# A change to a kernel

A Trainium2 kernel in raw Bass. Each change is traced through the code before it is run; then its result is given, and at the end why.

## The inputs

From the reference program:

~~~python
D_MODEL = 1024
BATCH = 1
SEQ = 1024
DEPTH = 1
GLA_HEADS = 4
GLA_DK = 64
GLA_DV = 128
GLA_QK_WIDTH = GLA_HEADS * GLA_DK
GLA_WIDTH = GLA_HEADS * GLA_DV
GATE_RANK = 16
GATE_NORMALIZER = 16.0
CHUNK = 64
CONV_WIDTH = D_MODEL // 2
CONV_GROUPS = 8
CONV_K = 3
MIX_WIDTH = GLA_WIDTH + CONV_WIDTH
D_FF = int(math.ceil(8 * D_MODEL / 3 / 256) * 256)
NORM_EPS = 1e-6
COL_Q = GLA_QK_WIDTH
COL_K = GLA_QK_WIDTH
COL_V = GLA_WIDTH
COL_G = GLA_WIDTH
COL_A = GATE_RANK
COL_CB = CONV_WIDTH
COL_CC = CONV_WIDTH
COL_CH = CONV_WIDTH
IN_COLS = COL_Q + COL_K + COL_V + COL_G + COL_A + COL_CB + COL_CC + COL_CH
CHUNK_2 = 128
A_WIDTH = D_MODEL
A_GROUPS = 8
A_GROUP_DIM = A_WIDTH // A_GROUPS
N_HEADS = 16
HEAD_DIM = 64
B_WIDTH = N_HEADS * HEAD_DIM
DILATED_PATTERNS = ((128, 1), (512, 4), (2048, 16))
BLOCK = 128
N_BRANCHES = 2
EPS = 1e-6
NEG_INF = -1e30
IN_COLS_2 = 3 * A_WIDTH + 4 * B_WIDTH + N_BRANCHES * D_MODEL
_drawn_inputs = setup_inputs
def setup_inputs(seed=0):
    out = dict(first_inputs(seed))
    for name, value in second_inputs(seed + 1).items():
        if name != "x":
            out[name + "_2"] = value
    return out
def setup_inputs(seed=0):
    import zlib
    import numpy as np
    out = dict(_drawn_inputs(seed))
    spreads = {}
    factors = {'b_gate': 8.0,
     'gla_norm_g': 6.447,
     'norm2_g': 4.673,
     'norm_f_g': 2.711,
     'b_s_2': 8.289,
     'g_v_2': 24.472}
    for name, (base, spread) in spreads.items():
        noise = np.random.default_rng([zlib.crc32(name.encode()), seed]).standard_normal(out[name].shape)
        drawn = base * np.exp(spread * noise) if base else spread * noise
        out[name] = __import__('jax').numpy.asarray(drawn.astype(out[name].dtype))
    for name, factor in factors.items():
        out[name] = (out[name] * factor).astype(out[name].dtype)
    return out
~~~

## The kernel

This version passes the check below. Parts that the changes do not touch are left out, as marked.

~~~python
import concourse.bass as bass
from concourse import mybir
from contextlib import ExitStack
import numpy as np
P = 128
D = 1024
S = 1024
KT = D // P
HALF = 512
EPS = 1e-6
GLA_HEADS, DK, DV, CHUNK, RANK = 4, 64, 128, 64, 16
NCH = S // CHUNK
NBLK = S // P
D_FF = 2816
HEADS, DH = 16, 64
PAIRS = HEADS // 2
U_A = 0
U_Q, U_K, U_V, U_G = 1, 3, 5, 9
U_CONV = 13
U_OUT = 25
FFN = [(33, 8, 49), (57, 8, 73), (81, 6, 93)]
U_AV = 101
U_QKV = 109
U_AU = 133
U_ATT = 141
U_PA, U_PB, U_WO = 173, 181, 189
UNITS = 197
V_G1, V_BG, V_GN, V_CW, V_G2, V_GF, V_H2, V_GV, V_FIN, V_SL = 0, 8, 10, 11, 23, 31, 39, 47, 55, 63
# ... lines 29 to 32 left out
    def plus(self, n):
        return Unit(self.c + n, self.reg, self.a)
# ... lines 35 to 37 left out
    def count(self, n=0):
        return self.c + n if self.reg is None else self.reg * self.a + (self.c + n)
# ... lines 40 to 45 left out
    def count(self, per, k):
        k += per * self.off
        return k if self.reg is None else self.reg * per + k
    def unit(self, m):
        c = U_ATT + 4 * self.off + m
        return Unit(c) if self.reg is None else Unit(c, self.reg, 4)
# ... lines 52 to 68 left out
ACT_STEPS = [
    "O p0 k p1 w p2 p3 e0 p4 e1 a p5 e2 p6 e3 d p7",
    "v0 v1 O e0 w p0 e1 p1 a e2 p2 d e3 p3 q",
# ... lines 72 to 85 stand in the diff
AT_KV = (10, 11)
AT_SCORES = (12, 14, 16, 18)
# ... lines 88 to 93 stand in the diff
    ALU = mybir.AluOpType
    ACT = mybir.ActivationFunctionType
    ctx = ExitStack()
    with ctx:
        at = {}
        top = (nc.sbuf_base + 63) // 64 * 64
        def place(name, cols, dt=f32, offset=None, rows=P):
            nonlocal top
            shape = [rows] + (list(cols) if isinstance(cols, (list, tuple)) else [cols])
            size = 4 * int(np.prod(shape[1:]))
            if offset is None:
                offset, top = top, top + (size + 63) // 64 * 64
            at[name] = offset
            return nc.alloc_sbuf_tensor_at(name, shape, dt, offset=offset)
        XH = place("x_hi", [KT, S], f32r)
        XL = place("x_lo", [KT, S], f32r)
        WR = place("w_raw", [2, KT, P])
        WH = place("w_hi", [2, KT, P], f32r)
        WL = place("w_lo", [2, KT, P], f32r)
        VEC = place("vectors", VECS)
        IDN = place("identity", P)
        ONES = place("ones", P)
        R = place("rstd", S)
        GG = place("gain_product", KT)
        DEC = place("chunk_decay", [2, NCH])
        STAT = place("softmax_stats", [4, 4])
        WGU = place("gate_up_w", 2 * P, rows=RANK)
        XR = place("residual", [KT, S])
        WK = place("work", [20, S])
        wk, xr = at["work"], at["residual"]
        TMP = 16
        MH = place("m_hi", [8, S], f32r, wk)
        ML = place("m_lo", [8, S], f32r, wk + 8 * 4 * S)
        VTOK = place("gla_v_tokens", [NBLK, GLA_HEADS * DV], f32, xr)
        KS = place("gla_k_s", [2, S], f32, xr + 4 * 4096)
        SC = place("gla_scores", [2, NBLK, P], f32, xr + 4 * 4096)
        KTOK = place("gla_k_tokens", [NBLK, GLA_HEADS * DK], f32, xr + 6 * 4096)
        ST = place("gla_states", [2, NCH, DV], f32, wk + U_V * 4096)
        ZE, ZZ, ZB = ([WK[:, c + j] for j in range(2)] for c in (13, 15, 17))
        RESET, GSQ, GT = WK[:, 19], WK[:, 18], WK[:, 19]
        MIXED = [XR[:, 6], XR[:, 7], WK[:, U_V], WK[:, U_V + 1], WK[:, 13], WK[:, 14], WK[:, 15], WK[:, 19]]
        Q2 = place("att_q", S, f32, xr)
        K2 = place("att_k", S, f32, xr + 4096)
        VT = place("att_v", S, f32, xr + 8192)
        QS = place("att_q_split", S, f32r, xr + 12288)
# ... lines 139 to 156 stand in the diff
        PD = psum("dense", [P, 2, S])
        PA = psum("aux", [P, 4, HALF])
# ... lines 159 to 161 left out
        d_ya, d_yb = dram("kept_ya", KT), dram("kept_yb", KT)
        d_ga, d_gb = dram("kept_ga", KT), dram("kept_gb", KT)
        def sem(name):
            return ctx.enter_context(nc.semaphore(name))
        x_in = [sem(f"x_in{k}") for k in range(KT)]
        vec_in, tab_in, gat_in = sem("vec_in"), sem("tab_in"), sem("gat_in")
        consts = sem("consts")
        w_raw = [sem("w_raw0"), sem("w_raw1")]
        w_hi, w_lo, mm_done, evac = sem("w_hi"), sem("w_lo"), sem("mm_done"), sem("evac")
        xh, x_ready = sem("xh"), sem("x_ready")
        sq, acc, ss, rr, rs = sem("sq"), sem("acc"), sem("ss"), sem("rr"), sem("rs")
        xr_scaled = sem("xr_scaled")
        cv, conv_out = sem("dve_step"), sem("conv_out")
        s_t, m_t, mh, m_ready = sem("silu_done"), sem("m_t"), sem("mh"), sem("m_ready")
        z_mm, z_abs, z_add, ga, gd = sem("z_mm"), sem("z_abs"), sem("z_add"), sem("gla_act"), sem("gla_dve")
# ... lines 177 to 179 left out
        g_silu, g_out = sem("g_silu"), sem("g_out")
        av_t, av_g, avn, v_tp, v_tc, mix_mm, mixed = (sem(n) for n in
            ("av_t", "av_g", "avn", "v_tp", "v_tc", "mix_mm", "mixed"))
        w_sel = sem("w_sel")
        sp_x, sp_mx, sp_t = sem("sp_x"), sem("sp_mx"), [sem("sp_t0"), sem("sp_t1")]
        au_g, mx_upd = sem("au_g"), sem("mx_upd")
        q_in, k_in, v_in, mx_in = sem("q_in"), sem("k_in"), sem("v_in"), sem("mx_in")
        q_hi, k_hi, q_lo, k_lo, bias = sem("q_hi"), sem("k_hi"), sem("q_lo"), sem("k_lo"), sem("bias")
        vt_tp, v_hi, v_lo = sem("vt_tp"), sem("v_hi"), sem("v_lo")
        s_ready, ttr, ex, rl, pn = sem("s_ready"), sem("ttr"), sem("ex"), sem("rl"), sem("pn")
        t_ready, ph, pl, pv, o_half, yh = (sem(n) for n in ("t_ready", "ph", "pl", "pv", "o_half", "yh"))
        g_act, ya_up, yb_up = sem("gate_act"), sem("ya_up"), sem("yb_up")
# ... lines 192 to 197 stand in the diff
        def vec(c, n=1):
            return VEC[:, c:c + n]
# ... lines 200 to 206 stand in the diff
            stage(first, 0, head=False)
            stage(first, 1, before=(first, 0))
            with engine.Fori(0, PAIRS - 1) as j:
                now, following = Pair(0, j), Pair(1, j)
                stage(now, 2, before=(now, 1), done=(now, 0))
                stage(now, 3, before=(now, 2), done=(now, 1))
                stage(following, 0, before=(now, 3), done=(now, 2))
                stage(following, 1, before=(following, 0), done=(now, 3))
            stage(final, 2, before=(final, 1), done=(final, 0))
            stage(final, 3, before=(final, 2), done=(final, 1), head=False)
        @block.sync
        def _(sp):
# ... lines 219 to 223 left out
            def loads(c, n):
                if n >= 2:
                    with sp.Fori(0, n // 2) as i:
                        load(Unit(c, i, 2))
                        load(Unit(c + 1, i, 2))
                if n % 2:
                    load(Unit(c + n - 1))
            sp.dma_start(VEC[:], vecs).then_inc(vec_in, 16)
            for k in range(KT):
                sp.dma_start(XR[:, k], xT[k]).then_inc(x_in[k], 16)
                if k < 2:
                    load(Unit(k))
            sp.dma_start(WGU[:], gate_up).then_inc(tab_in, 16)
# ... lines 237 to 259 stand in the diff
                    sp.wait_ge(k_lo, 2 * j + h)
                for t, sm, c in ((Q2, q_in, 0), (K2, k_in, 1)):
                    src = d_qkv[3 * j + c, h * DH:(h + 1) * DH, :]
                    sp.dma_start(t[0:DH], src).then_inc(sm, 16)
                    sp.dma_start(t[DH:P], src).then_inc(sm, 16)
            def load_v(j, first):
                if not first:
                    sp.wait_ge(vt_tp, 2 * j)
                sp.dma_start(VT[:], d_qkv[3 * j + 2]).then_inc(v_in, 16)
# ... lines 269 to 276 stand in the diff
                load(Unit(U_ATT + 2, j, 4))
                load(Unit(U_ATT + 3, j, 4))
# ... lines 279 to 281 left out
                load(Unit(U_ATT + 4, j, 4))
                load(Unit(U_ATT + 5, j, 4))
# ... lines 284 to 289 stand in the diff
                nonlocal n
                if n >= 2:
                    sp.wait_ge(*used[n - 2])
# ... lines 293 to 303 stand in the diff
            for k in range(KT):
                fetch(d_yb[k], m_ready, 22 + k + 1)
# ... lines 306 to 319 left out
        def _(pool):
            def split(u):
                pool.wait_ge(w_hi, u.count(1))
                pool.tensor_tensor(WL[:, u.slot], WR[:, u.slot], WH[:, u.slot].bitcast(f32),
                                   ALU.subtract).then_inc(w_lo, 1)
            def splits(c, n):
                if n >= 2:
                    with pool.Fori(0, n // 2) as i:
                        split(Unit(c, i, 2))
                        split(Unit(c + 1, i, 2))
                if n % 2:
                    split(Unit(c + n - 1))
# ... lines 332 to 349 left out
            splits(U_OUT + 2, U_AV + 4 - U_OUT - 2)
            pool.wait_ge(gat_in, 32)
# ... lines 352 to 358 stand in the diff
                pe.wait_ge(w_hi, u.count(1))
                pe.wait_ge(w_lo, u.count(1))
                if u.c >= 2:
                    pe.wait_ge(evac, u.count(-1))
                for t in range(2):
                    dst = PD[:, u.slot, t * HALF:(t + 1) * HALF]
                    for k in range(nk):
# ... lines 366 to 374 stand in the diff
                            between(t * nk + k)
            def units(c, n, **kw):
                if n >= 2:
                    with pe.Fori(0, n // 2) as i:
                        unit(Unit(c, i, 2), **kw)
                        unit(Unit(c + 1, i, 2), **kw)
                if n % 2:
                    unit(Unit(c + n - 1), **kw)
            def column_sums(count, src, bank=0):
                pe.wait_ge(acc, count)
                for t in range(2):
                    last = pe.matmul(PA[:, bank + t], ONES[:], src[:, t * HALF:(t + 1) * HALF],
                                     start=True, stop=True)
                last.then_inc(ss, 1)
# ... lines 389 to 459 left out
            for u in range(1, U_OUT):
# ... lines 461 to 468 left out
                    norm_sums(AT_NORM.index(u))
                if u in AT_SCORES:
# ... lines 471 to 491 stand in the diff
            units(U_QKV + 2, 4)
            def gating_transposes(g):
                pe.wait_ge(avn, g + 1)
                if g:
                    pe.wait_ge(v_tc, 2 * g)
                for b in range(NBLK):
                    last = pe.transpose(PA[:, b // 4, b % 4 * P:(b % 4 + 1) * P],
# ... lines 499 to 509 stand in the diff
                for b in range(NBLK):
                    last = pe.matmul(PA[:, 2 + b // 4, b % 4 * P:(b % 4 + 1) * P],
# ... lines 512 to 518 stand in the diff
                    pe.wait_ge(v_in, pair.count(16, 16))
                for b in range(4):
                    last = pe.transpose(PA[:, q, b * P:(b + 1) * P],
                                        VT[:, (4 * q + b) * P:(4 * q + b + 1) * P], IDN[:])
                last.then_inc(vt_tp, 1)
# ... lines 524 to 563 left out
            def stage(pair, m, before=None, **have):
                def between(g):
                    for kind, n in steps(PE_STEPS[m % 2][g], before=bool(before), first=m == 0):
# ... lines 567 to 570 left out
                        elif kind == "o":
                            weigh_v(*before, n)
                        else:
# ... lines 574 to 582 stand in the diff
            unit(Unit(U_WO), ready=(x_ready, 40))
            units(U_WO + 1, 7)
            column_sums(SQ_END + 8, WK[:, 0])
        @block.scalar
        def _(act):
            def split(u):
                if u.reg is None and u.c >= UNITS:
                    return
                act.wait_ge(w_raw[u.slot], u.turn(16, 1))
                if u.c >= 2:
                    act.wait_ge(mm_done, u.count(-1))
                act.copy(WH[:, u.slot], WR[:, u.slot]).then_inc(w_hi, 1)
            def splits(c, n):
                if n >= 2:
                    with act.Fori(0, n // 2) as i:
                        split(Unit(c, i, 2))
                        split(Unit(c + 1, i, 2))
                if n % 2:
                    split(Unit(c + n - 1))
# ... lines 602 to 617 left out
            for u in range(1, U_OUT):
# ... lines 619 to 655 left out
                if u in AT_O:
                    h = AT_O.index(u)
                    act.wait_ge(o_mm, h + 1)
                    act.copy(MIXED[h], one(PA[:, 2:4])).then_inc(o_cp, 1)
                    act.wait_ge(o_cp, h + 1)
# ... lines 661 to 685 stand in the diff
                    split(u.plus(2))
                    act.wait_ge(evac, u.count(1))
                    act.activation(WK[:, TMP + 1], WK[:, TMP], ACT.Silu).then_inc(s_t, 1)
                    split(u.plus(3))
                    act.wait_ge(m_t, i + (8 * n + 1))
                    act.copy(MH[:, i], WK[:, TMP + 3]).then_inc(mh, 1)
                if n < 2:
                    splits(down + 2, 8)
                else:
# ... lines 695 to 705 stand in the diff
            for k in range(KT):
                split(Unit(U_AV + k + 2))
                act.wait_ge(evac, U_AV + k + 1)
# ... lines 709 to 713 left out
            def keep(u, t):
                act.wait_ge(evac, u.count(1))
                act.dma_start(d_qkv[u.count(-U_QKV)], WK[:, 12 + t]).then_inc(sp_t[t], 16)
            def keeps(c, n):
                with act.Fori(0, n // 2) as i:
                    for s in range(2):
                        u = Unit(c + s, i, 2)
                        split(u.plus(2))
                        keep(u, s)
# ... lines 723 to 725 left out
            for g in range(KT):
                if g >= 2:
                    act.wait_ge(mix_mm, g - 1)
# ... lines 729 to 735 stand in the diff
                split(u.plus(2))
                act.wait_ge(evac, u.count(1))
# ... lines 738 to 749 stand in the diff
                act.wait_ge(ttr, pair.count(24, steps_before(m) + (b + 1) * (sb + 1)))
# ... lines 751 to 753 left out
            def p_hi(pair, m, k):
                base, sb = steps_before(m), m % 2
                lo = max(0, k - 4 * sb) * P
                bank = k % 2 if sb else 1
                act.wait_ge(t_ready, pair.count(24, base + k + 1))
                if k >= 2:
                    act.wait_ge(pv, pair.count(24, base + k - 1))
                act.copy(PH[:, k % 2, lo:HALF], PA[:, bank, lo:HALF]).then_inc(ph, 1)
            def o_part(pair, m):
                act.wait_ge(pv, pair.count(24, steps_before(m) + 4 + 4 * (m % 2)))
                act.copy(OT[0:DH], PA[DH:P, 3]).then_inc(o_half, 1)
            def gate(pair, m):
# ... lines 766 to 768 left out
                dst = (WK[:, 14], SBG[:], GAB[:, 0], GAB[:, 1])[m]
                act.wait_ge(evac, u.count(1))
                act.activation(dst, WK[:, 12 + u.slot], ACT.Tanh, scale=0.5).then_inc(g_act, 1)
            def store(pair, m):
                if m == 0:
                    act.wait_ge(ya_up, pair.count(1, 1))
                    act.dma_start(d_ya[pair.index()], MXL[:]).then_inc(sp_ya, 16)
                elif m >= 2:
                    act.wait_ge(g_act, pair.count(4, m + 1))
                    act.dma_start((d_ga, d_gb)[m - 2][pair.index()], GAB[:, m - 2]).then_inc(sp_t[m - 2], 16)
            def store_y(pair):
# ... lines 780 to 785 stand in the diff
                    elif kind == "p":
                        p_hi(*before, n)
# ... lines 788 to 801 left out
                    elif kind == "v" and m == 1:
                        if n == 0 and done:
                            act.wait_ge(pv, pair.count(24, 0))
# ... lines 805 to 829 stand in the diff
                if k == 0:
# ... lines 831 to 837 stand in the diff
                act.wait_ge(m1, k + 1)
                hi_part(k, XR[:, k], 0.5)
# ... lines 840 to 848 left out
        def _(dve):
            def lo_part(k, src, n, scale=None, H=XH, L=XL, made=xh, ready=x_ready):
                dve.wait_ge(made, n)
                if scale is None:
                    dve.tensor_tensor(L[:, k], src, H[:, k].bitcast(f32), ALU.subtract).then_inc(ready, 1)
                else:
                    dve.scalar_tensor_tensor(L[:, k], src, scale, H[:, k].bitcast(f32),
                                             ALU.mult, ALU.subtract).then_inc(ready, 1)
# ... lines 857 to 876 left out
            def scaled(u, dst):
                dve.wait_ge(mm_done, u.count(1))
                return dve.tensor_tensor(dst, PD[:, u.slot], R[:], ALU.mult).then_inc(evac, 1)
# ... lines 880 to 948 left out
            for u in range(U_OUT):
# ... lines 950 to 968 left out
                else:
                    O = MIXED[4 + c]
# ... lines 971 to 979 left out
                if u in AT_SCORES:
# ... lines 981 to 999 stand in the diff
                    scaled(u, WK[:, TMP])
                    scaled(u.plus(1), WK[:, TMP + 2])
                    dve.wait_ge(evac, u.count(2))
                    dve.wait_ge(s_t, i + (8 * n + 1))
                    dve.tensor_tensor(WK[:, TMP + 3], WK[:, TMP + 1], WK[:, TMP + 2], ALU.mult).then_inc(m_t, 1)
                    dve.wait_ge(mh, i + (8 * n + 1))
                    dve.tensor_tensor(ML[:, i], WK[:, TMP + 3], MH[:, i].bitcast(f32), ALU.subtract
                                      ).then_inc(m_ready, 1)
# ... lines 1008 to 1013 stand in the diff
                            dst = WK[:, TMP + 2 + t]
                            if k == 0:
                                dve.tensor_copy(dst, WK[:, TMP + t]).then_inc(acc, 1)
# ... lines 1017 to 1026 stand in the diff
            dve.wait_ge(rr, 3)
            chain(dve.scalar_tensor_tensor(V_, one(PA[:, 2:4]), 1.0 / D, U_, ALU.mult, ALU.mult))
            chain(dve.tensor_scalar(V_, V_, EPS, None, ALU.add))
            chain(dve.reciprocal(V_, V_))
            dve.tensor_tensor(V_, V_, U_, ALU.mult).then_inc(rr, 1)
# ... lines 1032 to 1039 left out
            def keep(u, first=False):
                if not first:
                    dve.wait_ge(sp_t[u.slot ^ 1], (u.plus(-U_QKV)).turn(16, 0))
                scaled(u, WK[:, 12 + (u.slot ^ 1)])
# ... lines 1044 to 1050 left out
            dve.wait_ge(rs, 5)
            for g in range(KT):
# ... lines 1053 to 1075 stand in the diff
            def head_q(pair, h):
                dve.wait_ge(q_hi, pair.count(2, h + 1))
                dve.scalar_tensor_tensor(QS[DH:P], Q2[DH:P], DH ** -0.5, QS[DH:P].bitcast(f32),
                                         ALU.mult, ALU.subtract).then_inc(q_lo, 1)
# ... lines 1080 to 1085 stand in the diff
                b, c = i - 4 * sb, c0 // HALF
                bank = 0 if sb and n % 2 else 2
# ... lines 1088 to 1107 left out
            def p_lo(pair, m, k):
                base, sb = steps_before(m), m % 2
                lo = max(0, k - 4 * sb) * P
                bank = k % 2 if sb else 1
                dve.wait_ge(ph, pair.count(24, base + k + 1))
                dve.tensor_tensor(PL[:, k % 2, lo:HALF], PA[:, bank, lo:HALF],
                                  PH[:, k % 2, lo:HALF].bitcast(f32), ALU.subtract).then_inc(pl, 1)
            def o_out(pair, m):
                h, sb = m // 2, m % 2
                dve.wait_ge(o_half, pair.count(4, m + 1))
                if m == 0:
# ... lines 1119 to 1140 stand in the diff
                    elif kind == "n":
                        normed(pair, m, n)
                    elif kind == "l":
# ... lines 1144 to 1152 stand in the diff
                        head_q(*after(pair, m))
                    elif kind == "k":
                        head_k(pair, m // 2)
                    elif kind == "z":
                        u = before[0].unit(before[1])
                        if before[1] >= 2:
                            dve.wait_ge(g_act, before[0].count(4, before[1] - 1))
# ... lines 1160 to 1162 left out
                    elif kind == "v" and m == 1:
                        dve.wait_ge(v_hi, pair.count(2, n + 1))
                        blk = VHL[:, :, 4 * n:4 * n + 4].rearrange("p h b d -> p b h d")
# ... lines 1166 to 1192 stand in the diff
                dve.scalar_tensor_tensor(XR[:, k], src, 1.0, PD[:, u.slot], ALU.add, ALU.mult
                                         ).then_inc(evac, 1)
            for k in range(KT):
                u = Unit(U_PB + k)
                src = loaded(LD_GB + k)
                dve.wait_ge(mm_done, u.c + 1)
# ... lines 1199 to 1252 left out
    count = sum(((d % r == 0) & (d <= w)).astype(np.float64) for w, r in ((128, 1), (512, 4), (2048, 16)))
    count = count * (d >= 0)
    logm = np.where(count > 0, np.log(np.maximum(count, 1)), -1e30).astype(np.float32)
    dist = np.where(count > 0, d, 0).astype(np.float32)
# ... lines 1257 to 1270 left out
~~~

## The check

Each version is built for the chip and then run in the instruction-level simulator with its race detector on. The run must end, and the outputs must be finite and agree with the reference within bounds. A version can fail by a data race, a semaphore race, a deadlock, NaN or inf, wrong values, a read of memory that it has not written, or a refusal by the build. The simulator fills memory that was never written with NaN and refuses most reads of bytes that still belong to an earlier tile.

## Change 1, to the kernel above

~~~diff
--- before.py
+++ after.py
@@ -72,14 +72,15 @@
 ]
 DVE_STEPS = [
     "O l0 k l1 z l2 r0 l3 r1 n0 l4 r2 n1 l5 r3 n2 l6 m n3 l7",
-    "v0 r0 v1 O r1 r2 z n0 l0 y r3 r4 n1 l1 r5 m r6 r7 n2 l2 b n3 l3 q",
+    "v0 r0 v1 O r1 r2 z n0 l0 r3 r4 n1 l1 r5 m r6 r7 n2 l2 b n3 l3 q",
 ]
-PE_REST = "t0 t1 o0 t2 o1 t3 o2 t4 o3 t5 o4 t6 o5 t7 o6 o7"
+PE_REST = "t0 t1/o0 t2/o1 t3/o2 t4/o3 t5/o4 t6/o5 t7/o6/o7///////".split("/")
+REST = "O X0 p0 p1 X1 X2 p2 X3 p3 X4 p4 X5 p5 X6 p6 X7 p7"
 def steps(text, before=True, done=True, head=True, first=True):
     for x in text.split():
         kind, n = x[0], int(x[1:] or 0)
-        if not ((kind in "topwlzamd" and not before) or (kind in "Oy" and not done)
-                or (kind in "bqk" and not head) or (kind in "vy" and not first)):
+        if not ((kind in "topwlzamd" and not before) or (kind == "O" and not done)
+                or (kind in "bqk" and not head) or (kind == "v" and not first)):
             yield kind, n
 AT_Z = 2
 AT_TURN = {5: (0, 1), 6: (2, 3, 4, 5), 7: (6, 7), 8: (8, 9), 9: (10, 11)}
@@ -88,6 +89,7 @@
 AT_O = (13, 15, 17, 19)
 AT_NORM = (14, 16, 18, 20)
 AT_SILU = 12
+AT_SPLIT = {21: (0, 1, 2), 22: (3, 4), 23: (5, 6), 24: (7,)}
 GD_ALL = 14
 def two_blocks(nc, xT, weights, vecs, gate_up, mix_w, mix_b, dist, logm, ident, out):
     f32, f32r = mybir.dt.float32, mybir.dt.float32r
@@ -139,18 +141,21 @@
         KH = place("att_k_hi", S, f32r, xr + 16384)
         KL = place("att_k_lo", S, f32r, xr + 20480)
         VHL = place("att_v_split", [2, NBLK, P], f32r, xr + 24576)
-        DIST = place("distances", S, f32, wk)
-        LOGM = place("log_counts", S, f32, wk + 4096)
-        BH = place("att_bias", S, f32, wk + 8192)
-        PH = place("att_p_hi", [2, HALF], f32r, wk + 12288)
-        PL = place("att_p_lo", [2, HALF], f32r, wk + 16384)
-        Y = place("att_y", S, f32, wk + 20480)
-        MXL = place("att_mixed", S, f32, wk + 24576)
-        SBG = place("att_b_gate", S, f32, wk + 28672)
-        GAB = place("att_gates", [2, S], f32, wk + 32768)
+        PB1 = place("att_p_late", [4, S], f32, wk)
+        PB0 = place("att_p_early", [4, HALF], f32, wk + 10 * 4096)
+        PH = place("att_p_hi", [2, HALF], f32r, wk + 4 * 4096)
+        PL = place("att_p_lo", [2, HALF], f32r, wk + 5 * 4096)
+        Y = place("att_y", S, f32, wk + 6 * 4096)
+        MXL = place("att_mixed", S, f32, wk + 7 * 4096)
+        DIST = place("distances", S, f32, wk + 8 * 4096)
+        LOGM = place("log_counts", S, f32, wk + 9 * 4096)
         OT = place("att_o_half", HALF, f32, wk + 15 * 4096)
-        PB1 = place("att_p_late", [4, S], f32, wk + TMP * 4096)
-        PB0 = place("att_p_early", [4, HALF], f32, wk + 40960)
+        BH = place("att_bias", S, f32, wk + TMP * 4096)
+        SBG = place("att_b_gate", S, f32, wk + 17 * 4096)
+        GAB = place("att_gates", [2, S], f32, wk + 18 * 4096)
+        WKR = place("work_split", [20, S], f32r, wk)
+        MIX_H = [WKR[:, t] for t in (9, 10, 11, 12, 2, 3, 4, 7)]
+        MIX_L = [WKR[:, t] for t in (0, 1, U_V, U_V + 1, 13, 14, 15, 19)]
         PBS = [PB0, PB1]
         def psum(name, shape):
             return ctx.enter_context(nc.psum_tensor(name, shape, f32))
@@ -192,6 +197,7 @@
         gated = sem("gated")
         sp_ya = sem("sp_ya")
         ld = [sem("ld0"), sem("ld1")]
+        a_in = [sem(f"y_a_in{t}") for t in range(3)]
         m1 = sem("merged")
         fin, outs = sem("fin"), sem("outs")
         turns = sem("turns")
@@ -200,7 +206,7 @@
         def one(t):
             return t.rearrange("p a n -> p (a n)")
         SQ_NORM2, SQ_F, SQ_V, SQ_END = 8, 16, 32, 40
-        LD_YA, LD_YB, LD_GB, LD_X = 0, 8, 24, 32
+        LD_YB, LD_GB, LD_X = 0, 16, 24
         block = ctx.enter_context(nc.Block())
         def all_stages(engine, stage):
             first, final = Pair(0), Pair(PAIRS - 1)
@@ -237,23 +243,14 @@
             sp.dma_start(IDN[:], ident).then_inc(tab_in, 16)
             loads(2, 22)
             sp.wait_ge(o_mm, GLA_HEADS)
-            for k in range(6):
+            for k in range(KT):
+                if k >= 6:
+                    sp.wait_ge(x_ready, 8 + k - 6 + 1)
                 sp.dma_start(XR[:, k], xT[k]).then_inc(x_in[k], 16)
-            loads(24, 4)
-            for k in (6, 7):
-                sp.wait_ge(x_ready, 8 + k - 6 + 1)
-                sp.dma_start(XR[:, k], xT[k]).then_inc(x_in[k], 16)
-            loads(28, U_AV + 4 - 28)
+            loads(24, U_AV + 4 - 24)
             sp.dma_start(WK[:, 10], mix_w).then_inc(gat_in, 16)
             sp.dma_start(WK[:, 11], mix_b).then_inc(gat_in, 16)
-            loads(U_AV + 4, U_ATT + 2 - U_AV - 4)
-            sp.wait_ge(sp_x, 16 * KT)
-            sp.wait_ge(sp_mx, 16 * KT)
-            for t in range(2):
-                sp.wait_ge(sp_t[t], 16 * 12)
-            sp.wait_ge(mm_done, U_ATT)
-            sp.dma_start(DIST[:], dist).then_inc(tab_in, 16)
-            sp.dma_start(LOGM[:], logm).then_inc(tab_in, 16)
+            loads(U_AV + 4, U_AU - U_AV - 4)
             def load_qk(j, h, first):
                 if not first:
                     sp.wait_ge(q_lo, 2 * j + h)
@@ -269,8 +266,16 @@
             def load_mixed(j):
                 sp.wait_ge(sp_ya, 16 * j + 16)
                 sp.dma_start(MXL[:], d_mix[j + 1]).then_inc(mx_in, 16)
+            sp.wait_ge(mix_mm, KT)
+            sp.dma_start(DIST[:], dist).then_inc(tab_in, 16)
+            sp.dma_start(LOGM[:], logm).then_inc(tab_in, 16)
+            sp.wait_ge(sp_x, 16 * KT)
+            for t in range(2):
+                sp.wait_ge(sp_t[t], 16 * 12)
             load_qk(0, 0, True)
             load_v(0, True)
+            loads(U_AU, 10)
+            sp.wait_ge(sp_mx, 16 * KT)
             sp.dma_start(MXL[:], d_mix[0]).then_inc(mx_in, 16)
             with sp.Fori(0, PAIRS - 1) as j:
                 load_qk(j, 1, False)
@@ -284,6 +289,14 @@
             load_qk(PAIRS - 1, 1, False)
             for m in range(4):
                 load(Unit(U_ATT + 4 * (PAIRS - 1) + 2 + m))
+            sp.wait_ge(sp_ya, 16 * KT)
+            sp.wait_ge(q_lo, HEADS)
+            sp.wait_ge(k_lo, HEADS)
+            sp.wait_ge(vt_tp, 2 * PAIRS)
+            for k in range(KT):
+                if k >= 3:
+                    sp.wait_ge(x_ready, 32 + k - 3 + 1)
+                sp.dma_start(XR[:, k % 3], d_ya[k]).then_inc(a_in[k % 3], 16)
             n = 0
             used = []
             def fetch(src, by, count):
@@ -293,11 +306,6 @@
                 used.append((by, count))
                 sp.dma_start(WK[:, TMP + n % 2], src).then_inc(ld[n % 2], 16)
                 n += 1
-            sp.wait_ge(sp_ya, 16 * KT)
-            sp.wait_ge(mm_done, U_PA)
-            sp.wait_ge(yh, 4 * PAIRS)
-            for k in range(KT):
-                fetch(d_ya[k], x_ready, 32 + k + 1)
             sp.wait_ge(sp_x, 16 * 2 * KT)
             for t in range(2):
                 sp.wait_ge(sp_t[t], 16 * (12 + KT))
@@ -352,7 +360,24 @@
             w3 = WK[:, 10].rearrange("p (g t) -> p g t", t=P)
             pool.affine_select(out=w3, in_=w3, compare_op=ALU.is_ge, fill=0.0, base=0,
                                pattern=[[0, KT], [1, P]], channel_multiplier=-1).then_inc(w_sel, 1)
-            splits(U_AV + 4, UNITS - U_AV - 4)
+            splits(U_AV + 4, U_ATT + 2 - U_AV - 4)
+            def stage(pair, m, before=None, done=None, head=True):
+                if m == 1 and done:
+                    gate_y(done[0])
+                if before:
+                    split(pair.unit(m).plus(1))
+                if m == 1:
+                    pool.wait_ge(gated, pair.count(2, 1))
+                    pool.wait_ge(mx_in, pair.count(16, 16))
+                    pool.tensor_tensor(MXL[:], MXL[:], WK[:, 14], ALU.mult).then_inc(ya_up, 1)
+            def gate_y(pair):
+                pool.wait_ge(yh, pair.count(4, 4))
+                pool.wait_ge(gated, pair.count(2, 2))
+                pool.tensor_tensor(Y[:], Y[:], SBG[:], ALU.mult).then_inc(yb_up, 1)
+            all_stages(pool, stage)
+            split(Unit(U_PA + 1))
+            gate_y(Pair(PAIRS - 1))
+            splits(U_PA + 2, UNITS - U_PA - 2)
         @block.tensor
         def _(pe):
             def unit(u, H=XH, L=XL, nk=KT, ready=None, between=None):
@@ -366,9 +391,10 @@
                         if ready and t == 0:
                             pe.wait_ge(ready[0], ready[1] + k + 1)
                         tok = slice(t * HALF, (t + 1) * HALF)
-                        pe.matmul(dst, WH[:, u.slot, k], H[:, k, tok], start=(k == 0), stop=False)
-                        pe.matmul(dst, WH[:, u.slot, k], L[:, k, tok], start=False, stop=False)
-                        last = pe.matmul(dst, WL[:, u.slot, k], H[:, k, tok], start=False, stop=(k == nk - 1))
+                        hi, lo = (H[k][:, tok], L[k][:, tok]) if isinstance(H, list) else (H[:, k, tok], L[:, k, tok])
+                        pe.matmul(dst, WH[:, u.slot, k], hi, start=(k == 0), stop=False)
+                        pe.matmul(dst, WH[:, u.slot, k], lo, start=False, stop=False)
+                        last = pe.matmul(dst, WL[:, u.slot, k], hi, start=False, stop=(k == nk - 1))
                         if t == 1 and k == nk - 1:
                             last.then_inc(mm_done, 1)
                         if between:
@@ -471,21 +497,23 @@
                     scores(AT_SCORES.index(u))
                 if u in AT_O:
                     outputs(AT_O.index(u))
-            unit(Unit(U_OUT), ready=(x_ready, 8))
-            units(U_OUT + 1, 7)
+            unit(Unit(U_OUT), H=MIX_H, L=MIX_L, ready=(x_ready, 8))
+            units(U_OUT + 1, 7, H=MIX_H, L=MIX_L)
             for n, (first, tiles, down) in enumerate(FFN):
                 if n == 0:
-                    unit(Unit(first), ready=(x_ready, 16))
-                    column_sums(16, WK[:, TMP + 2])
+                    unit(Unit(first), ready=(x_ready, 16),
+                         between=lambda g: column_sums(16, WK[:, TMP + 2]) if g == 8 else None)
                     unit(Unit(first + 1))
                     units(first + 2, 2 * tiles - 2)
                 else:
                     units(first, 2 * tiles)
                 unit(Unit(down), H=MH, L=ML, nk=tiles, ready=(m_ready, 8 * n))
                 units(down + 1, 7, H=MH, L=ML, nk=tiles)
-            unit(Unit(U_AV), ready=(x_ready, 24))
-            column_sums(31, WK[:, TMP + 2])
-            column_sums(32, WK[:, TMP + 3], 2)
+            def both_sums(g):
+                if g == 8:
+                    column_sums(31, WK[:, TMP + 2])
+                    column_sums(32, WK[:, TMP + 3], 2)
+            unit(Unit(U_AV), ready=(x_ready, 24), between=both_sums)
             units(U_AV + 1, 7)
             units(U_QKV, 2)
             column_sums(SQ_V + 8, WK[:, TMP + 2])
@@ -499,11 +527,7 @@
                                         WK[:, g, b * P:(b + 1) * P], IDN[:])
                     if b % 4 == 3:
                         last.then_inc(v_tp, 1)
-            pe.wait_ge(w_sel, 1)
-            gating_transposes(0)
-            for g in range(KT):
-                if g + 1 < KT:
-                    gating_transposes(g + 1)
+            def mixing(g):
                 pe.wait_ge(v_tc, 2 * g + 2)
                 if g:
                     pe.wait_ge(mixed, g)
@@ -512,7 +536,12 @@
                                      WK[:, 8 + g % 2, b * P:(b + 1) * P], WK[:, 10, g * P:(g + 1) * P],
                                      start=True, stop=True)
                 last.then_inc(mix_mm, 1)
-            units(U_QKV + 6, 18)
+            pe.wait_ge(w_sel, 1)
+            for g in range(KT):
+                gating_transposes(g)
+                unit(Unit(U_QKV + 6 + g))
+                mixing(g)
+            units(U_QKV + 6 + KT, 18 - KT)
             units(U_AU, 8)
             def v_transposes(pair, q):
                 if q == 0:
@@ -574,9 +603,10 @@
                             v_transposes(pair, n)
                 unit(pair.unit(m), between=between)
             all_stages(pe, stage)
-            for kind, k in steps(PE_REST):
-                (turn_p if kind == "t" else weigh_v)(Pair(PAIRS - 1), 3, k)
-            unit(Unit(U_PA), ready=(x_ready, 32))
+            def rest(g):
+                for kind, k in steps(PE_REST[g]):
+                    (turn_p if kind == "t" else weigh_v)(Pair(PAIRS - 1), 3, k)
+            unit(Unit(U_PA), ready=(x_ready, 32), between=rest)
             units(U_PA + 1, 7)
             unit(Unit(U_PB), H=MH, L=ML, ready=(m_ready, 22))
             units(U_PB + 1, 7, H=MH, L=ML)
@@ -661,25 +691,25 @@
                     if h:
                         act.wait_ge(o_ss, h)
                     act.activation(GSQ, MIXED[h], ACT.Square).then_inc(o_sq, 1)
+                for k in AT_SPLIT.get(u, ()):
+                    if k < 4:
+                        act.wait_ge(g_out, k + 1)
+                    else:
+                        act.wait_ge(conv_out, k - 3)
+                    act.copy(MIX_H[k], MIXED[k]).then_inc(xh, 1)
             def hi_part(k, src, scale=None):
                 if scale is None:
                     act.copy(XH[:, k], src).then_inc(xh, 1)
                 else:
                     act.activation(XH[:, k], src, ACT.Copy, scale=scale).then_inc(xh, 1)
             for k in range(KT):
-                if k < 4:
-                    act.wait_ge(g_out, k + 1)
-                else:
-                    act.wait_ge(conv_out, k - 3)
-                hi_part(k, MIXED[k])
-            for k in range(KT):
                 split(Unit(U_OUT + k + 2))
                 act.wait_ge(evac, U_OUT + k + 1)
+                hi_part(k, XR[:, k], vec(V_G2 + k))
                 square(XR[:, k], SQ_NORM2 + k)
-            for k in range(KT):
-                hi_part(k, XR[:, k], vec(V_G2 + k))
             root(2, WK[:, TMP + 3])
             act.preload_act_table(ACT.Silu)
+            act.wait_ge(gd, GD_ALL + 1)
             for n, (first, tiles, down) in enumerate(FFN):
                 with act.Fori(0, tiles) as i:
                     u = Unit(first, i, 2)
@@ -695,11 +725,9 @@
                     for k in range(8):
                         split(Unit(down + 2 + k))
                         act.wait_ge(evac, down + k + 1)
+                        hi_part(k, XR[:, k], GG[:, k:k + 1])
                         square(XR[:, k], SQ_F + 2 * k)
                         square(XR[:, k], SQ_F + 2 * k + 1, vec(V_GF + k))
-            act.wait_ge(gd, GD_ALL + 1)
-            for k in range(KT):
-                hi_part(k, XR[:, k], GG[:, k:k + 1])
             act.wait_ge(rr, 4)
             act.activation(R[:], WK[:, 8], ACT.Sqrt).then_inc(rs, 1)
             act.activation(WK[:, 9], WK[:, TMP + 3], ACT.Sqrt).then_inc(rs, 1)
@@ -729,7 +757,16 @@
                 for q in range(2):
                     act.wait_ge(v_tp, 2 * g + q + 1)
                     act.copy(WK[:, 8 + g % 2, q * HALF:(q + 1) * HALF], PA[:, q]).then_inc(v_tc, 1)
-            keeps(U_QKV + 6, 18)
+                u = Unit(U_QKV + 6 + g)
+                split(u.plus(2))
+                keep(u, g % 2)
+            keeps(U_QKV + 6 + KT, 18 - KT)
+            def head_q(pair, h):
+                act.wait_ge(q_in, pair.count(64, 32 * h + 32))
+                act.activation(QS[:], Q2[:], ACT.Copy, scale=DH ** -0.5).then_inc(q_hi, 1)
+            def head_k(pair, h):
+                act.wait_ge(k_in, pair.count(64, 32 * h + 32))
+                act.copy(KH[:], K2[:]).then_inc(k_hi, 1)
             act.preload_act_table(ACT.Gelu_apprx_tanh)
             for k in range(KT):
                 u = Unit(U_AU + k)
@@ -738,12 +775,9 @@
                 act.activation(WK[:, 14 + k % 2], WK[:, 12 + k % 2], ACT.Gelu_apprx_tanh).then_inc(au_g, 1)
                 act.wait_ge(mx_upd, k + 1)
                 act.dma_start(d_mix[k], WK[:, k]).then_inc(sp_mx, 16)
-            def head_q(pair, h):
-                act.wait_ge(q_in, pair.count(64, 32 * h + 32))
-                act.activation(QS[:], Q2[:], ACT.Copy, scale=DH ** -0.5).then_inc(q_hi, 1)
-            def head_k(pair, h):
-                act.wait_ge(k_in, pair.count(64, 32 * h + 32))
-                act.copy(KH[:], K2[:]).then_inc(k_hi, 1)
+                if k == 4:
+                    head_q(Pair(0), 0)
+                    head_k(Pair(0), 0)
             def exp_block(pair, m, b):
                 sb = m % 2
                 w = (4 * sb + b + 1) * P
@@ -780,6 +814,8 @@
                 act.wait_ge(yb_up, pair.count(1, 1))
                 act.dma_start(d_yb[pair.index()], Y[:]).then_inc(sp_x, 16)
             def stage(pair, m, before=None, done=None, head=True):
+                if m == 1 and not done:
+                    act.wait_ge(sp_mx, 16 * KT)
                 for kind, n in steps(ACT_STEPS[m % 2], bool(before), bool(done), head, m < 2):
                     if kind == "e":
                         exp_block(pair, m, n)
@@ -805,25 +841,25 @@
                         act.wait_ge(vt_tp, pair.count(2, n + 1))
                         act.copy(VHL[:, :, 4 * n:4 * n + 4, 0:DH].rearrange("p h b d -> p b h d"),
                                  PA[:, n].rearrange("p (b h d) -> p b h d", h=2, d=DH)).then_inc(v_hi, 1)
-            head_q(Pair(0), 0)
-            head_k(Pair(0), 0)
             act.preload_act_table(ACT.Exp)
             all_stages(act, stage)
             final = Pair(PAIRS - 1)
-            o_part(final, 2)
-            for k in range(8):
-                p_hi(final, 3, k)
+            act.wait_ge(mm_done, U_PA)
+            for kind, k in steps(REST):
+                if kind == "O":
+                    o_part(final, 2)
+                elif kind == "p":
+                    p_hi(final, 3, k)
+                else:
+                    act.wait_ge(a_in[k % 3], 16 * (k // 3 + 1))
+                    hi_part(k, XR[:, k % 3], 0.5)
+            split(Unit(U_PA + 1))
             o_part(final, 3)
-            split(Unit(U_PA + 1))
             gate(final, 3)
             store(final, 3)
             store_y(final)
             def loaded(n):
                 act.wait_ge(ld[n % 2], 16 * (n // 2 + 1))
-            act.wait_ge(mm_done, U_PA)
-            for k in range(KT):
-                loaded(LD_YA + k)
-                hi_part(k, WK[:, TMP + k % 2])
             for k in range(KT):
                 n = LD_YB + 2 * k
                 loaded(n)
@@ -831,7 +867,7 @@
                     for t in range(2):
                         act.wait_ge(sp_t[t], 16 * (12 + KT))
                     act.wait_ge(sp_x, 16 * 2 * KT)
-                act.copy(MH[:, k], WK[:, TMP + n % 2]).then_inc(mh, 1)
+                act.activation(MH[:, k], WK[:, TMP + n % 2], ACT.Copy, scale=0.5).then_inc(mh, 1)
                 split(Unit(U_PA + k + 2))
             for k in range(KT):
                 split(Unit(U_PB + k + 2))
@@ -981,19 +1017,22 @@
                     gla_scores(AT_SCORES.index(u))
                 if u in AT_NORM:
                     gla_norm(AT_NORM.index(u))
-            for k in range(KT):
-                lo_part(k, MIXED[k], 8 + k + 1)
+                for k in AT_SPLIT.get(u, ()):
+                    dve.wait_ge(xh, 8 + k + 1)
+                    dve.tensor_tensor(MIX_L[k], MIXED[k], MIX_H[k].bitcast(f32), ALU.subtract
+                                      ).then_inc(x_ready, 1)
             def add_to_residual(u, k):
                 dve.wait_ge(mm_done, u.count(1))
                 dve.tensor_tensor(XR[:, k], PD[:, u.slot], XR[:, k], ALU.add).then_inc(evac, 1)
             for k in range(KT):
                 dve.wait_ge(x_in[k], 32)
                 add_to_residual(Unit(U_OUT + k), k)
+                lo_part(k, XR[:, k], 16 + k + 1, vec(V_G2 + k))
                 add_square(SQ_NORM2 + k, k == 0, WK[:, TMP + 2])
-            for k in range(KT):
-                lo_part(k, XR[:, k], 16 + k + 1, vec(V_G2 + k))
             mean_recip(2, 2, WK[:, TMP + 3], D)
             dve.wait_ge(rs, 2)
+            dve.tensor_tensor(GG[:], vec(V_GF, KT), vec(V_H2, KT), ALU.mult).then_inc(gd, 1)
+            dve.wait_ge(gd, GD_ALL + 1)
             for n, (first, tiles, down) in enumerate(FFN):
                 with dve.Fori(0, tiles) as i:
                     u = Unit(first, i, 2)
@@ -1008,6 +1047,7 @@
                 for k in range(KT):
                     add_to_residual(Unit(down + k), k)
                     if n == 2:
+                        lo_part(k, XR[:, k], 24 + k + 1, GG[:, k:k + 1])
                         for t in range(2):
                             m = SQ_F + 2 * k + t
                             dve.wait_ge(sq, m + 1)
@@ -1017,10 +1057,6 @@
                             else:
                                 dve.wait_ge(acc, m - 1)
                                 dve.tensor_tensor(dst, dst, WK[:, TMP + t], ALU.add).then_inc(acc, 1)
-            dve.tensor_tensor(GG[:], vec(V_GF, KT), vec(V_H2, KT), ALU.mult).then_inc(gd, 1)
-            dve.wait_ge(gd, GD_ALL + 1)
-            for k in range(KT):
-                lo_part(k, XR[:, k], 24 + k + 1, GG[:, k:k + 1])
             U_, V_ = WK[:, TMP + 3], WK[:, 8]
             dve.wait_ge(ss, 4)
             mean_recip(3, 3, U_, D)
@@ -1053,23 +1089,15 @@
                 dve.scalar_tensor_tensor(WK[:, g], WK[:, g], vec(V_GV + g), RV, ALU.mult, ALU.mult
                                          ).then_inc(avn, 1)
             for g in range(KT):
+                keep(Unit(U_QKV + 6 + g))
                 dve.wait_ge(mix_mm, g + 1)
                 dve.tensor_tensor(WK[:, g].rearrange("p (b t) -> p b t", t=P),
                                   PA[:, 2:4].rearrange("p a (b t) -> p (a b) t", t=P),
                                   WK[:, 11, g * P:(g + 1) * P].unsqueeze(1).to_broadcast([P, NBLK, P]),
                                   ALU.add).then_inc(mixed, 1)
-            with dve.Fori(0, 9) as i:
+            with dve.Fori(0, (18 - KT) // 2) as i:
                 for s in range(2):
-                    keep(Unit(U_QKV + 6 + s, i, 2))
-            for s in range(2):
-                dve.wait_ge(sp_t[s], 16 * 12)
-            for k in range(KT):
-                if k >= 2:
-                    dve.wait_ge(au_g, k - 1)
-                scaled(Unit(U_AU + k), WK[:, 12 + k % 2])
-                dve.wait_ge(au_g, k + 1)
-                dve.wait_ge(mixed, KT)
-                dve.tensor_tensor(WK[:, k], WK[:, k], WK[:, 14 + k % 2], ALU.mult).then_inc(mx_upd, 1)
+                    keep(Unit(U_QKV + 6 + KT + s, i, 2))
             def head_bias(pair, h):
                 dve.scalar_tensor_tensor(BH[:], DIST[:], VEC[:, bass.ds(pair.index(2, V_SL + h), 1)],
                                          LOGM[:], ALU.mult, ALU.add).then_inc(bias, 1)
@@ -1080,6 +1108,20 @@
             def head_k(pair, h):
                 dve.wait_ge(k_hi, pair.count(2, h + 1))
                 dve.tensor_tensor(KL[:], K2[:], KH[:].bitcast(f32), ALU.subtract).then_inc(k_lo, 1)
+            for s in range(2):
+                dve.wait_ge(sp_t[s], 16 * 12)
+            for k in range(KT):
+                if k >= 2:
+                    dve.wait_ge(au_g, k - 1)
+                scaled(Unit(U_AU + k), WK[:, 12 + k % 2])
+                dve.wait_ge(au_g, k + 1)
+                dve.wait_ge(mixed, KT)
+                dve.tensor_tensor(WK[:, k], WK[:, k], WK[:, 14 + k % 2], ALU.mult).then_inc(mx_upd, 1)
+                if k == 4:
+                    dve.wait_ge(tab_in, 64)
+                    head_bias(Pair(0), 0)
+                    head_q(Pair(0), 0)
+                    head_k(Pair(0), 0)
             def biased(pair, m, n):
                 i, c0, w = chunks_of(m)[n]
                 base, sb = steps_before(m), m % 2
@@ -1119,22 +1161,15 @@
                     dve.wait_ge(sp_x, pair.count(16, 16 * KT))
                 dve.tensor_tensor(Y[h * DH:(h + 1) * DH, sb * HALF:(sb + 1) * HALF], PA[0:DH, 3],
                                   OT[0:DH], ALU.add).then_inc(yh, 1)
-            def gate_y(pair):
-                dve.wait_ge(yh, pair.count(4, 4))
-                dve.wait_ge(gated, pair.count(2, 2))
-                dve.scalar_tensor_tensor(Y[:], Y[:], 0.5, SBG[:], ALU.mult, ALU.mult).then_inc(yb_up, 1)
             def gate(pair, m):
                 if m < 2:
                     T = (WK[:, 14], SBG[:])[m]
                     dve.wait_ge(g_act, pair.count(4, m + 1))
                     dve.scalar_tensor_tensor(T, T, 1.0, WK[:, 12 + pair.unit(m).slot], ALU.add, ALU.mult
                                              ).then_inc(gated, 1)
-                if m == 0:
-                    dve.wait_ge(gated, pair.count(2, 1))
-                    dve.wait_ge(mx_in, pair.count(16, 16))
-                    dve.scalar_tensor_tensor(MXL[:], MXL[:], 0.5, WK[:, 14], ALU.mult, ALU.mult
-                                             ).then_inc(ya_up, 1)
             def stage(pair, m, before=None, done=None, head=True):
+                if m == 1 and not done:
+                    dve.wait_ge(sp_mx, 16 * KT)
                 for kind, n in steps(DVE_STEPS[m % 2], bool(before), bool(done), head, m < 2):
                     if kind == "r":
                         biased(pair, m, n)
@@ -1144,9 +1179,6 @@
                         p_lo(*before, n)
                     elif kind == "O":
                         o_out(*done)
-                    elif kind == "y":
-                        if m == 1:
-                            gate_y(done[0])
                     elif kind == "b":
                         head_bias(*after(pair, m))
                     elif kind == "q":
@@ -1166,27 +1198,24 @@
                         dve.tensor_tensor(blk[:, :, :, DH:P],
                                           PA[:, n].rearrange("p (b h d) -> p b h d", h=2, d=DH),
                                           blk[:, :, :, 0:DH].bitcast(f32), ALU.subtract).then_inc(v_lo, 1)
-            dve.wait_ge(tab_in, 64)
-            head_bias(Pair(0), 0)
-            head_q(Pair(0), 0)
-            head_k(Pair(0), 0)
             all_stages(dve, stage)
             final = Pair(PAIRS - 1)
-            o_out(final, 2)
-            for k in range(8):
-                p_lo(final, 3, k)
-            o_out(final, 3)
-            gate_y(final)
+            for kind, k in steps(REST):
+                if kind == "O":
+                    o_out(final, 2)
+                elif kind == "p":
+                    p_lo(final, 3, k)
+                else:
+                    lo_part(k, XR[:, k % 3], 32 + k + 1, 0.5)
             dve.wait_ge(g_act, final.count(4, 2))
             scaled(final.unit(3), WK[:, 12 + final.unit(3).slot])
-            for k in range(KT):
-                lo_part(k, WK[:, TMP + k % 2], 32 + k + 1)
+            o_out(final, 3)
             def loaded(n):
                 dve.wait_ge(ld[n % 2], 16 * (n // 2 + 1))
                 return WK[:, TMP + n % 2]
             for k in range(KT):
                 n = LD_YB + 2 * k
-                lo_part(k, WK[:, TMP + n % 2], 22 + k + 1, H=MH, L=ML, made=mh, ready=m_ready)
+                lo_part(k, WK[:, TMP + n % 2], 22 + k + 1, 0.5, H=MH, L=ML, made=mh, ready=m_ready)
                 u = Unit(U_PA + k)
                 dve.wait_ge(mm_done, u.c + 1)
                 src = loaded(n + 1)
~~~

### Trace

1. The diff, hunk by hunk.
 - DVE_STEPS loses "y". PE_REST becomes a list, REST is new, and the `steps` filters follow.
 - AT_SPLIT is new.
 - The SBUF map changes: PB1 rows 0-3, PH 4, PL 5, Y 6, MXL 7, DIST 8, LOGM 9, PB0 10-11, OT 15, BH 16, SBG 17, GAB 18-19. Views WKR, MIX_H and MIX_L are new.
 - Semaphores a_in[3] are new, and the LD_* offsets move.
 - SP: the x reload of tiles 6 and 7 moves, the weight loads are regrouped around U_AU, DIST/LOGM and the first q/k/v loads are moved, and ya loads go to XR rows 0-2.
 - Pool: stage and gate_y are new.
 - PE: `unit` accepts lists, column sums move inside units, and mixing is interleaved with units 115-122.
 - ACT and DVE: splits of MIXED, norm2 and GG parts move earlier. The first head moves into the U_AU loop at k == 4, the tail is interleaved, and the 0.5 factors move.

2. MIX_H/MIX_L. MIX_H[0..3] are rows 9-12, and MIX_H[4..7] are 2, 3, 4, 7. MIX_L[k] for k >= 2 is the same row as MIXED[k] (5, 6, 13, 14, 15, 19), so the subtraction is elementwise in place after `dve.wait_ge(xh, 8 + k + 1)`. L[0], L[1] are rows 0 and 1. Whether the convolution still uses rows 0-4 at units 21-24 is in left-out lines. PE waits x_ready 9..16 through `ready=(x_ready, 8)`. Later writes near those rows: squares go to rows 16/17 (judging by the FFN code) and the sum to 18. Row 19 is written by mean_recip for norm 2, whose input sums are made inside unit 33, after all U_OUT matmuls on PE.

3. SP around unit 24. `sp.wait_ge(x_ready, 8 + k - 6 + 1)` now precedes `loads(24, ...)`. Does x_ready 9 or 10 need weight 24? It comes at u=21 of the DVE loop. The explicit ACT splits restart at U_OUT+2 = 27, so the loop to u=24 covers up to 26, that is u+2. At u=21 that is unit 23, which `loads(2, 22)` supplied. No cycle there.

4. Norm 2 and final norm. XH[k] is rewritten after evac U_OUT+k+1. Its last reader is unit 24, since U_OUT reads MIX_H. In FFN 2 XH[k] is rewritten after evac 94+k; units 81-92 are done and the down units read MH. GG is made before the FFN, with `act.wait_ge(gd, GD_ALL + 1)` and the DVE twin ahead of its readers. Column sums at g == 8 write PA while the open group is in PD, so they clear no written-bits of that group. V_ (row 8) is written after ss 4, which follows the last down matmul on PE.

5. Mixing loop. At g=0 PE does transposes, unit 115, then mixing. DVE `keep(Unit(115))` has slot 1, so it writes row 12, and ACT `keep(u, 0)` reads row 12. At g=1 unit 116 uses row 13 and t=1. At g=7 unit 122 uses row 13. PE at g+1 waits v_tc 2g+2, which ACT gives before its own split and keep. ACT `split(u.plus(2))` at g=0 is unit 117 and needs mm_done 116, which is unit 115 finished. The loop moves on while the weights are loaded. At g=7 it splits 124.

6. Weight supply at the end of QKV. SP now issues `loads(U_AV + 4, U_AU - U_AV - 4)`: c=105, n=133-101-4=28, so units 105 to 132. Then come, in SP order, `sp.wait_ge(mix_mm, KT)`, DIST, LOGM, `sp.wait_ge(sp_x, 16 * KT)`, and `sp.wait_ge(sp_t[t], 16 * 12)` for both t. Only after load_qk and load_v does `loads(U_AU, 10)` start with unit 133. The removed code issued loads up to U_ATT+1 = 142 before the sp_t waits. Who gives the twelfth store on each sp_t?

7. The 24 QKV units are 109-132, and stores alternate between t=0 and t=1. The 12th store for t=0 is unit 131, for t=1 unit 132. These come from ACT `keeps(U_QKV + 6 + KT, 18 - KT)`, i.e. c=123, n=10, five trips.
 - i=0: split(125), keep(123), split(126), keep(124).
 - i=2: split(129), keep(127), split(130), keep(128).
 - i=4: `split(u.plus(2))` with u=131 is split(133), placed before keep(131).

8. Does split(133) need the load SP holds back? `act.wait_ge(w_raw[u.slot], u.turn(16, 1))`: slot 1. The body of `turn` is left out, but unit 1 must need 16 and each later odd unit 16 more, so unit 133 needs 16*(66+1)=1072. Odd loads up to 131 number 66, giving 1056. The early return is only for c >= UNITS = 197. So ACT stops at w_raw[1] >= 1072 with sp_t[0] at 176.

9. Could another queue load weight 133, or raise sp_t? The printed `load` calls are all in the SP block. sp_t[0] grows only by ACT's own DMA starts, and the next is keep(131), behind the blocked split. SP waits for 192 and never reaches `loads(U_AU, 10)`. The two instructions wait on each other: SP for sp_t[0] 192, ACT for w_raw[1] 1072. No timing avoids it, because both orders are program order on one queue.

10. Remaining places. BH in row 16, the head work at k == 4, pool's gate_y, the a_in ring over XR rows 0-2 and the tail all come after this point. LOGM/DIST in rows 8-9 follow mix_mm 8, when their readers on PE are finished. The 0.5 factors balance: ya gets 0.5 in both `hi_part(..., 0.5)` and `lo_part(..., 0.5)`, and yb in both the MH and ML parts.

11. Weighing. The wait cycle between SP and ACT at unit 133 is certain on every schedule and is met before any attention code. The unseen convolution rows are only a possible, unshown risk. The forecast is a deadlock: ACT on the raw weights of U_AU, SP on the last q/k/v stores.

Verdict before the run: it deadlocks (chance of passing: 3 in 100).

### Result

The version deadlocked.

~~~text
DeadlockException: Deadlock detected!
simulate(): machine quiescent with 6 timeline(s) still parked — deadlock:
  Core 0: SP waits for ACT, ACT waits for SP.
  The program has branches, so an instruction said to be still to come may never run.
  Core 0: SP is stuck at I-208 (EventSemaphore, just before kernel.py:260): sp_t0 (Sem163) is 176 and must be >= 192. ACT I-7338 (DMACopy, kernel.py:744) adds 16 on each pass of its loop, and ACT is stuck in that loop at I-9652; 2 more instructions would add to it.
  Core 0: ACT is stuck at I-9652 (FusedRegOps, just before kernel.py:624): w_raw1 (Sem113) is 1056 and must be >= 1072. SP I-230 (DMACopy, kernel.py:228) would add 16, but comes 10 instructions after I-208, where SP is stuck; 15 more instructions would add to it.
  Core 0: PE is stuck at I-4770 (EventSemaphore, just before kernel.py:395): w_hi (Sem114) is 133 and must be >= 134. ACT I-7330 (TensorCopy, kernel.py:624) adds 1 on each pass of its loop, and ACT is stuck in that loop at I-9652; 39 more instructions would add to it.
  Core 0: DVE is stuck at I-8725 (EventSemaphore, just before kernel.py:915): sp_t0 (Sem163) is 176 and must be >= 192. ACT I-7338 (DMACopy, kernel.py:744) adds 16 on each pass of its loop, and ACT is stuck in that loop at I-9652; 2 more instructions would add to it.
  Core 0: PL is stuck at I-610 (TensorTensor, kernel.py:331): w_hi (Sem114) is 133 and must be >= 134. ACT I-7330 (TensorCopy, kernel.py:624) adds 1 on each pass of its loop, and ACT is stuck in that loop at I-9652; 39 more instructions would add to it.
~~~

## Trying a fix

Steps 7 to 9 found this: SP at I-208 holds `sp_t0` 176 of 192, ACT holds `w_raw1` 1056 of 1072. Weight 133 must precede SP's store waits; so must 134, for `split(134)` stands before `keep(132)`. Moving both loads leaves ACT's order alone.

~~~diff
--- before.py
+++ after.py
@@ -251,5 +251,5 @@
             sp.dma_start(WK[:, 10], mix_w).then_inc(gat_in, 16)
             sp.dma_start(WK[:, 11], mix_b).then_inc(gat_in, 16)
-            loads(U_AV + 4, U_AU - U_AV - 4)
+            loads(U_AV + 4, U_AU + 2 - U_AV - 4)
             def load_qk(j, h, first):
                 if not first:
@@ -275,5 +275,5 @@
             load_qk(0, 0, True)
             load_v(0, True)
-            loads(U_AU, 10)
+            loads(U_AU + 2, 8)
             sp.wait_ge(sp_mx, 16 * KT)
             sp.dma_start(MXL[:], d_mix[0]).then_inc(mx_in, 16)
~~~

SP now loads 105 to 134, then 135 to 142; both counts are even and the slots keep their parity. ACT can split 133 and 134 and give both twelfth stores, and unit 135 is first split in the U_AU loop. The risk is a fault in the attention stages or tail that the deadlock hid, such as a race over the moved rows; their printed waits seem sufficient, so a pass is likely. Chance of passing: 77 in 100.

The patched version passed the check.

The pass confirms that the deadlock is gone and that the later stages hid no second fault that the check finds; it was not run on a chip. The try also took it that `load`, whose body is left out, waits for nothing that stands behind SP's store waits; the pass bears that out. The patch cures. It gives up some order: DIST, LOGM and the first q, k and v loads now follow two more weight loads. The try's "must precede" holds only while ACT splits ahead: putting `keep(131)` and `keep(132)` before both splits would break the cycle too.

## Why change 1 failed

The rule comes from the code: each queue follows program order, so the units that ACT splits ahead of a store must not have their loads behind SP's wait for that store. The old `loads(U_AV + 4, U_ATT + 2 - U_AV - 4)` reached unit 142 before those waits. A chip would hang too (not run): the semaphore waits are unsatisfiable, which the Trainium skill's "Debugging Trainium Hangs" lists as a cause of hangs.

The trace in hindsight. The forecast of a deadlock was right, and steps 6 to 9 decided it. Step 8 inferred the left-out body of `turn`, and step 9 assumed that no left-out line loads unit 133; the message bears both out. Step 2 left the convolution's use of rows 0-4 open because those lines are left out. The patched version keeps that row map, so its pass settles the doubt for the simulator. The same pass covers the tail, the first head's work and the a_in ring, which step 10 touched only briefly.

To carry over. When a change moves a wait on one queue ahead of other work of that queue, find everything that the signalling queue waits for before it gives the signal, prefetched units included, and check that none of it stands behind the moved wait.
